# A change to a kernel

A Trainium2 kernel in Tile. Each change is traced through the code before it is run; then its result is given, and at the end why.

## The inputs

From the reference program:

~~~python
D_MODEL = 2048
BATCH = 1
SEQ = 512
DEPTH = 1
ATT_HEADS = 16
ATT_KV_HEADS = 2
HEAD_DIM = 64
ATT_WIDTH = ATT_HEADS * HEAD_DIM
KV_WIDTH = ATT_KV_HEADS * HEAD_DIM
GROUP = ATT_HEADS // ATT_KV_HEADS
WINDOW = 128
BLOCK = 128
ROT_DIM = HEAD_DIM // 4
ROPE_THETA = 500000.0
HG_HEADS = 8
HG_EXPAND = 128
HG_HEAD_V = 128
HG_F_WIDTH = HG_HEADS * HG_EXPAND
HG_V_WIDTH = HG_HEADS * HG_HEAD_V
CHUNK = 64
N_LB = DEPTH + 1
FFN_HIDDEN = ((8 * D_MODEL // 3 + 255) // 256) * 256
N_MOD = 6
IN_COLS = ATT_WIDTH + 2 * KV_WIDTH + 2 * HG_F_WIDTH + 2 * HG_V_WIDTH + 2 * D_MODEL
EPS = 1e-6
kernel_name = "hybrid_swa_sink_hgrn2_gated_block"
_drawn_inputs = setup_inputs
def setup_inputs(seed: int = 0) -> dict:
    key = jax.random.key(seed)
    ks = jax.random.split(key, 20)
    f32 = jnp.float32
    nrm = lambda k, shape, scale: (jax.random.normal(k, shape, f32) * scale)
    gain = lambda k, shape: 1.0 + 0.05 * jax.random.normal(k, shape, f32)
    offsets = jax.random.randint(ks[2], (BATCH, 1), 0, 4096, dtype=jnp.int32)
    positions = (offsets + jnp.arange(SEQ, dtype=jnp.int32)[None, :]).astype(jnp.int32)
    return {
        "x": nrm(ks[0], (BATCH, SEQ, D_MODEL), 1.0),
        "c": nrm(ks[1], (BATCH, D_MODEL), 1.0),
        "positions": positions,
        "w_ada": nrm(ks[3], (DEPTH, D_MODEL, N_MOD * D_MODEL), 0.5 * D_MODEL ** -0.5),
        "b_ada": nrm(ks[4], (DEPTH, N_MOD * D_MODEL), 0.02),
        "g_pre_mix": gain(ks[5], (DEPTH, D_MODEL)),
        "g_post_mix": gain(ks[6], (DEPTH, D_MODEL)),
        "g_pre_ffn": gain(ks[7], (DEPTH, D_MODEL)),
        "g_post_ffn": gain(ks[8], (DEPTH, D_MODEL)),
        "w_in": nrm(ks[9], (DEPTH, D_MODEL, IN_COLS), D_MODEL ** -0.5),
        "attn_sinks": nrm(ks[10], (DEPTH, ATT_HEADS), 1.0),
        "w_attn_proj": nrm(ks[11], (DEPTH, ATT_WIDTH, D_MODEL), ATT_WIDTH ** -0.5),
        "hg_lower_bounds": nrm(ks[12], (N_LB, HG_F_WIDTH), 0.5),
        "hg_norm": gain(ks[13], (DEPTH, HG_HEAD_V)),
        "w_hgrn_proj": nrm(ks[14], (DEPTH, HG_V_WIDTH, D_MODEL), HG_V_WIDTH ** -0.5),
        "w_out": nrm(ks[15], (DEPTH, D_MODEL, D_MODEL), D_MODEL ** -0.5),
        "w_ffn_in": nrm(ks[16], (DEPTH, D_MODEL, 2 * FFN_HIDDEN), D_MODEL ** -0.5),
        "w_ffn_out": nrm(ks[17], (DEPTH, FFN_HIDDEN, D_MODEL), FFN_HIDDEN ** -0.5),
    }
def setup_inputs(seed=0):
    import zlib
    import numpy as np
    out = dict(_drawn_inputs(seed))
    spreads = {}
    factors = {'g_post_ffn': 2.677, 'attn_sinks': 5.022, 'hg_lower_bounds': 4.117, 'hg_norm': 3.365}
    for name, (base, spread) in spreads.items():
        noise = np.random.default_rng([zlib.crc32(name.encode()), seed]).standard_normal(out[name].shape)
        drawn = base * np.exp(spread * noise) if base else spread * noise
        out[name] = __import__('jax').numpy.asarray(drawn.astype(out[name].dtype))
    for name, factor in factors.items():
        out[name] = (out[name] * factor).astype(out[name].dtype)
    return out
~~~

## The kernel

This version passes the check below. Parts that the changes do not touch are left out, as marked.

~~~python
import math
from contextlib import ExitStack
import concourse.bass as bass
import concourse.tile as tile
from concourse import mybir
from concourse._compat import with_exitstack
F32 = mybir.dt.float32
F32R = mybir.dt.float32r
I32 = mybir.dt.int32
AF = mybir.ActivationFunctionType
ALU = mybir.AluOpType
AX = mybir.AxisListType
P = 128
S = 512
NTB = S // P
D = 2048
KC = D // P
HID = 5632
HC = HID // P
HG = 8
EPS = 1e-6
LEVELS = (32, 16, 8, 4, 2, 1, 64)
GRP = 4
NGRP = HC // GRP
DVE_KC = 4
MAGIC = 12582912.0
TWO_PI = 2.0 * math.pi
C1 = 6.28125
C2 = 0.0019350051879882812
C3 = TWO_PI - C1 - C2
PI_DOWN = 3.1415925
FIRST = {"ident": P, "ones": P, "c": KC, "gpre": 2 * KC, "bada": 2 * KC}
REST = {"amask": 256, "hmask": 6 * 32, "sink": 16, "lb": 2 * HG, "hgain": 1, "invf": 8}
class _Background:
    def __init__(self):
        self.waiting, self.live, self.now, self.width = [], [], 0, 2
    def add(self, chain):
        task = [chain, 0]
        self.waiting.append(task)
        return task
    def _step(self, task):
        try:
            task[1] = self.now + (next(task[0]) or 1)
        except StopIteration:
            self.live.remove(task)
            task[0] = None
    def tick(self):
        self.now += 1
        while self.waiting and len(self.live) < self.width:
            task = self.waiting.pop(0)
            task[1] = self.now
            self.live.append(task)
        for task in self.live:
            if task[1] <= self.now:
                self._step(task)
                return
    def finish(self, tasks=None):
        while (self.live or self.waiting) if tasks is None else any(t[0] is not None for t in tasks):
            self.tick()
@with_exitstack
def kernel_body(
    ctx: ExitStack,
    tc: tile.TileContext,
    x: bass.AP,
    first_c: bass.AP,
    rest_c: bass.AP,
    pos: bass.AP,
    ada_r: bass.AP,
    ada_l: bass.AP,
    bada_l: bass.AP,
    g_post: bass.AP,
    w_qa: bass.AP,
    w_kv: bass.AP,
    w_ih: bass.AP,
    w_hg: bass.AP,
    w_gate: bass.AP,
    w_ap: bass.AP,
    w_hp: bass.AP,
    w_out: bass.AP,
    w_fi: bass.AP,
    w_fo: bass.AP,
    out: bass.AP,
):
    nc = tc.nc
    bg = _Background()
    ctx.enter_context(tc.manual_schedule(engines={mybir.EngineType.PE}))
    PSUM = bass.MemoryType.PSUM
    const = ctx.enter_context(tc.tile_pool(name="const", bufs=1))
    actx = ExitStack()
    actp = actx.enter_context(tc.tile_pool(name="actp", bufs=1))
    staging = ExitStack()
    stage = staging.enter_context(tc.tile_pool(name="stage", bufs=3))
    dram = ctx.enter_context(tc.tile_pool(name="dram", bufs=1, space=bass.MemoryType.DRAM))
    banks = ExitStack()
    psum = {
        "acc": banks.enter_context(tc.tile_pool(name="psa", bufs=5, space=PSUM)),
        "bg": banks.enter_context(tc.tile_pool(name="psb", bufs=3, space=PSUM)),
    }
    def acc_bank():
        return psum["acc"].tile([P, 512], F32, name="acc", tag="acc")
    def bg_bank():
        return psum["bg"].tile([P, 512], F32, name="bg", tag="bg" if psum["bg"] is not psum["acc"] else "acc")
    ahead = [20]
    def load_w(ap, width=1024):
        with tc.high_priority(offset=ahead[0]):
            raw = stage.tile([P, 1024], F32, name="wraw", tag="wraw")
            hi = stage.tile([P, 1024], F32R, name="whi", tag="whi")
            lo = stage.tile([P, 1024], F32R, name="wlo", tag="wlo")
            nc.sync.dma_start(raw[:, :width], ap)
            nc.scalar.copy(out=hi[:, :width], in_=raw[:, :width])
            nc.vector.tensor_tensor(
                out=lo[:, :width], in0=raw[:, :width], in1=hi[:, :width].bitcast(F32), op=ALU.subtract
            )
        return hi, lo
    def split(hi, lo, src):
        nc.scalar.copy(out=hi, in_=src)
        nc.vector.tensor_tensor(out=lo, in0=src, in1=hi.bitcast(F32), op=ALU.subtract)
    def mm3(pt, a, b, first, last):
        (ahi, alo), (bhi, blo) = a, b
        nc.tensor.matmul(pt, lhsT=ahi, rhs=bhi, start=first, stop=False)
        nc.tensor.matmul(pt, lhsT=ahi, rhs=blo, start=False, stop=False)
        nc.tensor.matmul(pt, lhsT=alo, rhs=bhi, start=False, stop=last)
    def tblock(wap, idx, xs, tok=slice(0, S)):
        pt = acc_bank()[:, tok]
        nk = len(xs)
        for half in range(nk // 8):
            whi, wlo = load_w(wap[idx * (nk // 8) + half])
            for j in range(8):
                k = half * 8 + j
                cs = slice(j * P, (j + 1) * P)
                mm3(pt, (whi[:, cs], wlo[:, cs]), (xs[k][0][:, tok], xs[k][1][:, tok]), k == 0, k == nk - 1)
                if j % 2:
                    bg.tick()
        return pt
    def nunit(wap, idx0, xs, evac, tbs=range(NTB)):
        pts = {tb: acc_bank() for tb in tbs}
        nk = len(xs)
        for t in range(nk // 2):
            whi, wlo = load_w(wap[idx0 + t])
            for tb in tbs:
                ts_ = slice(tb * P, (tb + 1) * P)
                for j in range(2):
                    k = 2 * t + j
                    cs = slice(j * 512, (j + 1) * 512)
                    mm3(pts[tb], (xs[k][0][:, ts_], xs[k][1][:, ts_]), (whi[:, cs], wlo[:, cs]),
                        k == 0, k == nk - 1)
                if t == nk // 2 - 1:
                    evac(tb, pts[tb])
                bg.tick()
    apair = [(actp.tile([P, 2, S], F32R, name=f"ahi{k}"), actp.tile([P, 2, S], F32R, name=f"alo{k}")) for k in range(KC // 2)]
    acts = [(apair[k // 2][0][:, k % 2], apair[k // 2][1][:, k % 2]) for k in range(KC)]
    right = ExitStack()
    vp = right.enter_context(tc.tile_pool(name="vp", bufs=1, side="right"))
    first = const.tile([P, sum(FIRST.values())], F32, name="first")
    rest = vp.tile([P, sum(REST.values())], F32, name="rest")
    pos_i = vp.tile([P, NTB], I32, name="pos_i")
# ... lines 157 to 170 left out
    ab = const.tile([P, 2, 2, KC], F32, name="ab")
    def rstd(ss, n, width, pool):
        r = pool.tile([P, width], F32, name="rstd", tag="rstd", bufs=2)
        nc.vector.tensor_scalar(out=r, in0=ss, scalar1=1.0 / n, scalar2=EPS, op0=ALU.mult, op1=ALU.add)
        nc.scalar.activation(out=r, in_=r, func=AF.Sqrt)
        nc.vector.reciprocal(out=r, in_=r)
        return r
    lb = const.tile([P, HG], F32, name="lb")
    oml = const.tile([P, HG], F32, name="oml")
    cos_t = const.tile([P, NTB, 8], F32, name="cos_t")
    sin_t = const.tile([P, NTB, 8], F32, name="sin_t")
    def prep_tables(pool):
        mx = pool.tile([P, HG], F32, name="lbm")
        e = pool.tile([P, 2, HG], F32, name="lbe")
        nc.vector.tensor_tensor(out=mx, in0=lbr[:, 0], in1=lbr[:, 1], op=ALU.max)
        for i in range(2):
            nc.vector.tensor_tensor(out=e[:, i], in0=lbr[:, i], in1=mx, op=ALU.subtract)
        nc.scalar.activation(out=e, in_=e, func=AF.Exp)
        nc.vector.tensor_tensor(out=mx, in0=e[:, 0], in1=e[:, 1], op=ALU.add)
        nc.vector.reciprocal(out=mx, in_=mx)
        nc.vector.tensor_tensor(out=lb, in0=e[:, 0], in1=mx, op=ALU.mult)
        nc.vector.tensor_scalar(out=oml, in0=lb, scalar1=-1.0, scalar2=1.0, op0=ALU.mult, op1=ALU.add)
        pf = pool.tile([P, NTB], F32, name="posf")
        ang = pool.tile([P, NTB, 8], F32, name="ang")
        n = pool.tile([P, NTB, 8], F32, name="angn")
        nc.vector.tensor_copy(pf, pos_i)
        for tb in range(NTB):
            nc.vector.tensor_scalar(out=ang[:, tb], in0=invf, scalar1=pf[:, tb:tb + 1], scalar2=None, op0=ALU.mult)
        for m in (4096.0, 1.0):
            nc.vector.tensor_scalar(out=n, in0=ang, scalar1=1.0 / (m * TWO_PI), scalar2=MAGIC,
                                    op0=ALU.mult, op1=ALU.add)
            nc.vector.tensor_scalar(out=n, in0=n, scalar1=MAGIC, scalar2=None, op0=ALU.subtract)
            for cc in (C1, C2, C3):
                nc.vector.scalar_tensor_tensor(out=ang, in0=n, scalar=-m * cc, in1=ang,
                                               op0=ALU.mult, op1=ALU.add)
        nc.vector.tensor_scalar(out=ang, in0=ang, scalar1=PI_DOWN, scalar2=-PI_DOWN, op0=ALU.min, op1=ALU.max)
        nc.scalar.activation(out=sin_t, in_=ang, func=AF.Sin)
        nc.scalar.activation(out=n, in_=ang, func=AF.Sin, scale=0.5)
        nc.vector.tensor_tensor(out=n, in0=n, in1=n, op=ALU.mult)
        nc.vector.tensor_scalar(out=cos_t, in0=n, scalar1=-2.0, scalar2=1.0, op0=ALU.mult, op1=ALU.add)
    def ada_acc(pool, tiles, kcs, width, bias_row, bufs):
        acc = pool.tile([P, 512], F32, name="adaacc", tag="adaacc", bufs=2)
        nc.vector.memset(acc[:, :width], 0.0)
        nc.gpsimd.dma_start(acc[0:1, :width], bias_row)
        kc = 0
        for ap in tiles:
            t = pool.tile([P, 2048], F32, name="ada", tag="ada", bufs=bufs)
            nc.sync.dma_start(t, ap)
            for j in range(kcs):
                nc.vector.scalar_tensor_tensor(
                    out=acc[:, :width], in0=t[:, j * width:(j + 1) * width], scalar=c_sb[:, kc:kc + 1],
                    in1=acc[:, :width], op0=ALU.mult, op1=ALU.add)
                kc += 1
        return acc
    hT = acts
    q0_banks = [acc_bank() for _ in range(NTB)]
    v_half = [vp.tile([P, NTB, 512], F32, name=f"v{i}") for i in range(2)]
    left = ExitStack()
    kvp = left.enter_context(tc.tile_pool(name="kvp", bufs=1))
    kv = [kvp.tile([P, 512], F32, name=f"kv{i}") for i in range(2)]
    with tc.tile_pool(name="ramp", bufs=1, reuse_waits="tile") as rp:
        xt = rp.tile([P, NTB, D], F32, name="xt")
        ss = rp.tile([P, NTB], F32, name="ss")
        for tb in range(NTB):
            nc.sync.dma_start(xt[:, tb], x[tb * P:(tb + 1) * P])
        nc.sync.dma_start(rest, rest_c)
        nc.sync.dma_start(pos_i, pos)
        c_pad = rp.tile([P, KC, 32], F32, name="c_pad")
        nc.vector.memset(c_pad, 0.0)
        nc.vector.tensor_copy(c_pad[:, :, 0], c_sb)
        nc.vector.tensor_scalar(out=bada1[:, 0], in0=bada1[:, 0], scalar1=1.0, scalar2=None, op0=ALU.add)
        for tb in range(NTB):
            nc.scalar.activation(out=v_half[1].rearrange("p n v -> p (n v)"), in_=xt[:, tb], func=AF.Square, accum_out=ss[:, tb:tb + 1])
            r = rstd(ss[:, tb:tb + 1], D, 1, rp)
            nc.vector.tensor_scalar(out=xt[:, tb], in0=xt[:, tb], scalar1=r, scalar2=None, op0=ALU.mult)
        weights = {}
        def ada_block(k):
            pm = bg_bank()
            part = rp.tile([P, 256], F32, name="part", tag="part", bufs=2)
            for t in range(2):
                wt = rp.tile([P, 2048], F32, name="ada", tag="ada", bufs=4)
                nc.sync.dma_start(wt, ada_r[2 * k + t])
                for j in range(8):
                    kc, g = 8 * t + j, j % 4
                    w = wt[:, j * 256:(j + 1) * 256]
                    if kc == 0:
                        nc.vector.tensor_scalar(out=part, in0=w, scalar1=c_sb[:, 0:1], scalar2=None, op0=ALU.mult)
                    elif kc < DVE_KC:
                        nc.vector.scalar_tensor_tensor(out=part, in0=w, scalar=c_sb[:, kc:kc + 1], in1=part,
                                                       op0=ALU.mult, op1=ALU.add)
                    else:
                        nc.tensor.matmul(pm[32 * g:32 * g + 32, 0:256], lhsT=c_pad[:, kc], rhs=w,
                                         start=(kc < DVE_KC + 4), stop=(kc >= 12), tile_position=(0, 32 * g))
            nc.vector.tensor_tensor(out=part, in0=part, in1=pm[:, 0:256], op=ALU.add)
            return pm, part
        def make_h(k, pm, part):
            for i in range(2):
                nc.tensor.matmul(pm[:, 256 + i:257 + i], lhsT=part[:, i * P:(i + 1) * P], rhs=ones[:, 0:1], start=True, stop=True)
            pt = bg_bank()
            for tb in range(NTB):
                nc.tensor.transpose(pt[:, tb * P:(tb + 1) * P], xt[:, tb, k * P:(k + 1) * P], ident)
            nc.vector.tensor_scalar(out=ab[:, 0, 0, k:k + 1], in0=pm[:, 256:257], scalar1=bada1[:, 0, k:k + 1],
                                    scalar2=gpre[:, 0, k:k + 1], op0=ALU.add, op1=ALU.mult)
            nc.vector.tensor_tensor(out=ab[:, 0, 1, k:k + 1], in0=pm[:, 257:258], in1=bada1[:, 1, k:k + 1], op=ALU.add)
            h = rp.tile([P, S], F32, name="h", tag="h", bufs=2)
            nc.scalar.activation(out=h, in_=pt, func=AF.Identity, scale=ab[:, 0, 0, k:k + 1], bias=ab[:, 0, 1, k:k + 1])
            split(acts[k][0], acts[k][1], h)
        def q_part(k):
            if k % 2 == 0:
                weights["q"] = load_w(w_qa[k // 2])
            qhi, qlo = weights["q"]
            cs = slice((k % 2) * 512, (k % 2) * 512 + 512)
            for tb in range(NTB):
                ts_ = slice(tb * P, (tb + 1) * P)
                mm3(q0_banks[tb], (acts[k][0][:, ts_], acts[k][1][:, ts_]), (qhi[:, cs], qlo[:, cs]), k == 0, k == KC - 1)
        def v_part(k):
            vhi, vlo = load_w(w_ih[k // 2])
            for tb in range(NTB):
                ts_ = slice(tb * P, (tb + 1) * P)
                pv = acc_bank() if tb % 2 == 0 else bg_bank()
                for j in range(2):
                    xh = acts[k - 1 + j]
                    cs = slice(j * 512, j * 512 + 512)
                    mm3(pv, (xh[0][:, ts_], xh[1][:, ts_]), (vhi[:, cs], vlo[:, cs]), j == 0, j == 1)
                dst = v_half[0][:, tb]
                if k == 1:
                    nc.vector.tensor_copy(dst, pv)
                else:
                    nc.vector.tensor_tensor(out=dst, in0=dst, in1=pv, op=ALU.add)
        def kv_part(t):
            whi, wlo = load_w(w_kv[t])
            for half in range(2):
                pk = acc_bank() if half == 0 else bg_bank()
                for i in range(2):
                    tb = 2 * half + i
                    ts_ = slice(tb * P, (tb + 1) * P)
                    for j in range(4):
                        xh = acts[4 * t + j]
                        cs = slice(j * 256, j * 256 + 256)
                        mm3(pk[:, i * 256:i * 256 + 256], (xh[0][:, ts_], xh[1][:, ts_]), (whi[:, cs], wlo[:, cs]),
                            i == 0 and j == 0, i == 1 and j == 3)
                if t == 0:
                    nc.vector.tensor_copy(kv[half], pk)
                else:
                    nc.vector.tensor_tensor(out=kv[half], in0=kv[half], in1=pk, op=ALU.add)
        for k in range(KC + 1):
            if k < KC:
                pm, part = ada_block(k)
            if k > 0:
                q_part(k - 1)
            if k < KC:
                make_h(k, pm, part)
            if k > 0 and k % 2 == 0:
                v_part(k - 1)
            if k > 0 and k % 4 == 0:
                kv_part(k // 4 - 1)
            if k == 4:
                prep_tables(rp)
    ahead[0] = 120
    o_dram = dram.tile([HG, P, S], F32, name="o_dram")
    hp = right.enter_context(tc.tile_pool(name="hgw", bufs=1, side="right"))
    def project(hd):
        pq = tblock(w_hg, hd * 3, hT)
        q = hp.tile([P, S], F32, name="q", tag="q", bufs=4)
        nc.scalar.activation(out=q, in_=pq, func=AF.Sigmoid)
        nc.vector.tensor_tensor(out=q, in0=q, in1=pq, op=ALU.mult)
        pf = tblock(w_hg, hd * 3 + 1, hT)
        f = hp.tile([P, S], F32, name="f", tag="f")
        nc.scalar.activation(out=f, in_=pf, func=AF.Sigmoid)
        nc.vector.tensor_scalar(out=f, in0=f, scalar1=oml[:, hd:hd + 1], scalar2=lb[:, hd:hd + 1],
                                op0=ALU.mult, op1=ALU.add)
        key = hp.tile([P, S], F32, name="key", tag="key", bufs=4)
        nc.vector.tensor_scalar(out=key, in0=f, scalar1=-1.0, scalar2=1.0, op0=ALU.mult, op1=ALU.add)
        nc.scalar.activation(out=f, in_=f, func=AF.Ln)
        b = hp.tile([P, S], F32, name="b", tag="b", bufs=4)
        for tb in range(NTB):
            ts_ = slice(tb * P, (tb + 1) * P)
            nc.vector.tensor_tensor_scan(out=b[:, ts_], data0=ones, data1=f[:, ts_], initial=0.0, op0=ALU.mult, op1=ALU.add)
        return q, key, b
    gates = {}
    def project_g(hd):
        pg = tblock(w_hg, hd * 3 + 2, hT)
        gates[hd] = hp.tile([P, S], F32, name="sg", tag="sg", bufs=3)
        nc.scalar.activation(out=gates[hd], in_=pg, func=AF.Sigmoid)
    def recur(hd, q, key, b):
        bc = b.rearrange("p (n t) -> p n t", t=P)
        vh = v_half[hd // 4][:, :, (hd % 4) * P:(hd % 4 + 1) * P]
        kd = xp.tile([P, 3, P], F32, name="kd", tag="kd", bufs=2)
        nc.vector.tensor_tensor(out=kd, in0=bc[:, 0:3, P - 1:P].broadcast_to([P, 3, P]), in1=bc[:, 0:3], op=ALU.subtract)
        nc.scalar.activation(out=kd, in_=kd, func=AF.Exp)
        nc.vector.tensor_tensor(out=kd, in0=kd, in1=key.rearrange("p (n t) -> p n t", t=P)[:, 0:3], op=ALU.mult)
        qe = xp.tile([P, S], F32, name="qe", tag="qe", bufs=2)
        nc.scalar.activation(out=qe, in_=b, func=AF.Exp)
        ebl = xp.tile([P, NTB], F32, name="ebl", tag="ebl", bufs=2)
        nc.vector.tensor_copy(ebl, qe.rearrange("p (n t) -> p n t", t=P)[:, :, P - 1])
        nc.vector.tensor_tensor(out=qe, in0=qe, in1=q, op=ALU.mult)
        X = xp.tile([P, 7, S], F32, name="X", tag="X", bufs=2)
        for li, m in enumerate(LEVELS):
            bv = b.rearrange("p (n a m) -> p n a m", a=2, m=m)
            xv = X[:, li].rearrange("p (n a m) -> p n a m", a=2, m=m)
            nb = S // (2 * m)
            ref = bv[:, :, 0, m - 1:m].broadcast_to([P, nb, m])
            nc.vector.tensor_tensor(out=xv[:, :, 0], in0=ref, in1=bv[:, :, 0], op=ALU.subtract)
            nc.vector.tensor_tensor(out=xv[:, :, 1], in0=bv[:, :, 1], in1=ref, op=ALU.subtract)
        nc.scalar.activation(out=X, in_=X, func=AF.Exp)
        yield 7 if hd else 10
        pk = bg_bank()
        for tb in range(3):
            nc.tensor.transpose(pk[:, tb * P:(tb + 1) * P], kd[:, tb], ident)
        kdn = xp.tile([P, 3, P], F32, name="kdn", tag="kdn", bufs=2)
        nc.scalar.copy(out=kdn, in_=pk[:, 0:384].rearrange("p (n t) -> p n t", t=P))
        for li, m in enumerate(LEVELS):
            xv = X[:, li].rearrange("p (n a m) -> p n a m", a=2, m=m)
            nc.vector.tensor_tensor(out=xv[:, :, 0], in0=xv[:, :, 0],
                                    in1=key.rearrange("p (n a m) -> p n a m", a=2, m=m)[:, :, 0], op=ALU.mult)
            nc.vector.tensor_tensor(out=xv[:, :, 1], in0=xv[:, :, 1],
                                    in1=q.rearrange("p (n a m) -> p n a m", a=2, m=m)[:, :, 1], op=ALU.mult)
        yield 3
        pu = bg_bank()
        for tb in range(3):
            nc.tensor.matmul(pu[:, tb * P:(tb + 1) * P], lhsT=kdn[:, tb], rhs=vh[:, tb], start=True, stop=True)
        st = xp.tile([P, 3, P], F32, name="st", tag="st", bufs=2)
        nc.scalar.copy(out=st[:, 0], in_=pu[:, 0:P])
        for tb in (1, 2):
            nc.vector.scalar_tensor_tensor(out=st[:, tb], in0=st[:, tb - 1], scalar=ebl[:, tb:tb + 1],
                                           in1=pu[:, tb * P:(tb + 1) * P], op0=ALU.mult, op1=ALU.add)
        yield 5
        sct = scT[hd % 2]
        for tb in range(NTB):
            t0 = tb * P
            pb = bg_bank()
            psv = pb[:, 0:192].rearrange("p (l t) -> p l t", t=32)
            for li in range(6):
                for a in range(4):
                    sub = slice(t0 + 32 * a, t0 + 32 * a + 32)
                    lhs, rhs = (X[:, li + 1, sub], X[:, li + 1, sub]) if li < 5 else (key[:, sub], q[:, sub])
                    nc.tensor.matmul(psv[32 * a:32 * a + 32, li], lhsT=lhs, rhs=rhs, start=True, stop=True,
                                     tile_position=(0, 32 * a))
            for a in (0, 2):
                nc.tensor.matmul(pb[32 * a:32 * a + 32, 192:224], lhsT=X[:, 0, t0 + 32 * a:t0 + 32 * a + 32],
                                 rhs=X[:, 0, t0 + 32 * a + 32:t0 + 32 * a + 64], start=True, stop=True, tile_position=(0, 32 * a))
            nc.tensor.matmul(pb[0:64, 256:320], lhsT=X[:, 6, t0:t0 + 64], rhs=X[:, 6, t0 + 64:t0 + P], start=True, stop=True)
            pm = xp.tile([P, 6, 32], F32, name="pm", tag="tmp", bufs=2)
            nc.vector.tensor_tensor(out=pm, in0=psv, in1=hmask, op=ALU.mult)
            for a in range(4):
                rows = slice(32 * a, 32 * a + 32)
                nc.vector.tensor_reduce(out=sct[rows, tb, 32 * a:32 * a + 32], in_=pm[rows].rearrange("p l t -> p t l"),
                                        axis=AX.X, op=ALU.add)
# ... lines 419 to 425 left out
        ss = xp.tile([P, NTB], F32, name="hss", tag="hss", bufs=2)
        on = xp.tile([P, NTB, P], F32, name="hon", tag="hon", bufs=2)
# ... lines 428 to 439 left out
        oT = xp.tile([P, S], F32, name="oT", tag="tmp", bufs=2)
# ... lines 441 to 443 left out
    a_dram = dram.tile([8, P, S], F32, name="a_dram")
    def rope(pool, t, tb, nh):
        cs = cos_t[:, tb].unsqueeze(1).broadcast_to([P, nh, 8])
        sn = sin_t[:, tb].unsqueeze(1).broadcast_to([P, nh, 8])
        tmp = pool.tile([P, 4, 8, 8], F32, name="ropet", tag="ropet", bufs=1)
        t1, t2 = t[:, :, 0:8], t[:, :, 8:16]
        nc.vector.tensor_tensor(out=tmp[:, 0, :nh], in0=t1, in1=cs, op=ALU.mult)
        nc.vector.tensor_tensor(out=tmp[:, 1, :nh], in0=t2, in1=sn, op=ALU.mult)
        nc.vector.tensor_tensor(out=tmp[:, 2, :nh], in0=t2, in1=cs, op=ALU.mult)
        nc.vector.tensor_tensor(out=tmp[:, 3, :nh], in0=t1, in1=sn, op=ALU.mult)
        nc.vector.tensor_tensor(out=t1, in0=tmp[:, 0, :nh], in1=tmp[:, 1, :nh], op=ALU.subtract)
        nc.vector.tensor_tensor(out=t2, in0=tmp[:, 2, :nh], in1=tmp[:, 3, :nh], op=ALU.add)
    with tc.tile_pool(name="attw", bufs=1, reuse_waits="tile") as ap_:
        kT = ap_.tile([P, 4, S], F32R, name="kT")
        def prep_k(tb):
            src = kv[tb // 2][:, (tb % 2) * 256:(tb % 2) * 256 + 256]
            kn = ap_.tile([P, 2, 64], F32, name="kn", tag="kn", bufs=2)
            nc.scalar.copy(out=kn, in_=src[:, 0:P].rearrange("p (g d) -> p g d", g=2))
            rope(ap_, kn, tb, 2)
            ks = ap_.tile([P, 2, 2, 2, 64], F32R, name="ks", tag="qT", bufs=3)
# ... lines 464 to 468 left out
            for i in range(2):
                for g in range(2):
                    sl = slice((2 * i + g) * P, (2 * i + g + 1) * P)
                    nc.tensor.transpose(pt[:, sl], ks[:, i, g].bitcast(F32).rearrange("p a d -> p (a d)"), ident)
            nc.scalar.copy(out=kT[:, :, tb * P:(tb + 1) * P], in_=pt.rearrange("p (j t) -> p j t", j=4))
        def evac_q(tb, pt):
            qn = ap_.tile([P, 8, 64], F32, name="qn", tag="qn", bufs=4)
            nc.scalar.mul(qn, pt.rearrange("p (h d) -> p h d", h=8), 0.125)
            rope(ap_, qn, tb, 8)
            return qn
        def attend4(g, tb, half, qn):
            h0 = g * 8 + half * 4
            qs = ap_.tile([P, 4, 2, 64], F32R, name="qs", tag="qs", bufs=3)
            split(qs[:, :, 0], qs[:, :, 1], qn[:, half * 4:half * 4 + 4])
            yield 3
            qT = ap_.tile([P, 4, P], F32R, name="qT", tag="qT", bufs=3)
# ... lines 485 to 490 left out
            sb = ap_.tile([P, 4, 256], F32, name="sc", tag="sc", bufs=3)
            m, negm, den, es = (ap_.tile([P, 4], F32, name=nm, tag=nm, bufs=3) for nm in ("m", "negm", "den", "es"))
# ... lines 493 to 517 left out
            for kb in range(k0 // P, 2):
# ... lines 519 to 521 left out
                pT = ap_.tile([P, 512], F32, name="pT", tag="pT", bufs=3)
# ... lines 523 to 531 left out
            at = ap_.tile([P, 2, P], F32, name="at", tag="at", bufs=1)
            nc.scalar.copy(out=at, in_=po[:, 0:256].rearrange("p (j t) -> p j t", j=2))
            nc.gpsimd.dma_start(a_dram[h0 // 2:h0 // 2 + 2, :, tb * P:(tb + 1) * P].rearrange("j p t -> p j t"), at)
        def attend(g, tb, qn):
            return [bg.add(attend4(g, tb, half, qn)) for half in range(2)]
# ... lines 537 to 543 left out
        def ev_q(tb, pt):
            bg.finish(tasks[tb])
            late.extend(attend(1, tb, evac_q(tb, pt)))
# ... lines 547 to 554 left out
    with tc.tile_pool(name="xp", bufs=1, side="right", reuse_waits="tile") as xp:
        scT = [xp.tile([P, NTB, P], F32, name=f"scT{i}") for i in range(2)]
# ... lines 557 to 559 left out
        def ev_v(tb, pt):
            nc.scalar.copy(out=v_half[1][:, tb], in_=pt)
        nunit(w_ih, 8, hT, ev_v)
        for hd in range(4, HG):
            bg.finish(tasks[hd - 4:hd - 3])
# ... lines 565 to 575 left out
    x1_dram = dram.tile([S, D], F32, name="x1_dram")
    G1p = ExitStack()
    G1 = G1p.enter_context(tc.tile_pool(name="g1", bufs=1, reuse_waits="tile")).tile([P, D], F32, name="G1")
    g2_dram = dram.tile([P, D], F32, name="g2_dram")
    with tc.tile_pool(name="mrg", bufs=1, reuse_waits="tile") as mp:
        def reload(src):
            pairs = []
            with tc.high_priority(offset=200):
                for i in range(0, 8, 2):
                    raw = stage.tile([P, 1024], F32, name="wraw", tag="wraw")
                    nc.sync.dma_start(raw.rearrange("p (a t) -> p a t", a=2), src[i:i + 2].rearrange("a p t -> p a t"))
                    for a in range(2):
                        hh = (mp.tile([P, S], F32R, name=f"bhi{i + a}", tag=f"bhi{i + a}"),
                              mp.tile([P, S], F32R, name=f"blo{i + a}", tag=f"blo{i + a}"))
                        split(hh[0], hh[1], raw[:, a * S:(a + 1) * S])
                        pairs.append(hh)
            return pairs
        def late_ada(pool, i, post):
# ... lines 594 to 596 left out
            if i < 8:
                for j in range(4):
                    nc.tensor.matmul(pm[:, j:j + 1], lhsT=acc[:, j * P:(j + 1) * P], rhs=ones[:, 0:1], start=True, stop=True)
                if i < 4:
                    ks = slice(4 * i, 4 * i + 4)
                    nc.vector.scalar_tensor_tensor(out=ab[:, 1, 0, ks], in0=pm[:, 0:4], scalar=1.0,
                                                   in1=gpre[:, 1, ks], op0=ALU.add, op1=ALU.mult)
                else:
                    ks = slice(4 * i - 16, 4 * i - 12)
                    nc.vector.tensor_copy(ab[:, 1, 1, ks], pm[:, 0:4])
            else:
                nc.tensor.matmul(pm, lhsT=ones, rhs=acc, start=True, stop=True)
                sl = slice((i % 4) * 512, (i % 4) * 512 + 512)
                dst = post[:, sl]
                if i >= 12:
                    dst = pool.tile([P, 512], F32, name="g2p", tag="g2p", bufs=2)
# ... lines 613 to 621 left out
        m1 = [mp.tile([P, S], F32, name=f"m1_{i}") for i in range(KC)]
        def gate(pg):
            sg = mp.tile([P, S], F32, name="sgm", tag="sgm", bufs=6)
            nc.scalar.activation(out=sg, in_=pg, func=AF.Sigmoid)
            return sg
# ... lines 627 to 629 left out
        sgs.append(gate(tblock(w_gate, 5, hT)))
        for dc in range(KC):
            py = tblock(w_ap, dc, attn)
            nc.vector.tensor_tensor(out=m1[dc], in0=sgs.pop(0), in1=py, op=ALU.mult)
            if dc % 3 != 2:
                bg.add(late_ada(mp, next(pieces), G1))
            if dc + 6 < KC + 4:
                sgs.append(gate(tblock(w_gate, dc + 6, hT)))
        sgs.append(gate(tblock(w_gate, KC + 4, hT)))
        om = reload(o_dram)
        for dc in range(KC):
            if 5 <= dc + 4 < KC:
                sgs.append(gate(tblock(w_gate, KC + dc + 4, hT)))
            py = tblock(w_hp, dc, om)
            sg = sgs.pop(0)
            nc.vector.tensor_tensor(out=sg, in0=sg, in1=py, op=ALU.mult)
            nc.vector.tensor_tensor(out=m1[dc], in0=m1[dc], in1=sg, op=ALU.add)
            if dc % 2 == 0 and dc < 10:
                bg.add(late_ada(mp, next(pieces), G1))
        bg.finish()
        for k in range(KC):
            split(acts[k][0], acts[k][1], m1[k])
    f_dram = dram.tile([7, NGRP, P, 1024], F32, name="f_dram")
    fftx, hidx, rightB, leftA = ExitStack(), ExitStack(), ExitStack(), ExitStack()
    fft = []
    ccp = hidx.enter_context(tc.tile_pool(name="ccp", bufs=1, side="right", reuse_waits="tile"))
    nb = rightB.enter_context(tc.tile_pool(name="nrmb", bufs=1, side="right", reuse_waits="tile"))
    na = leftA.enter_context(tc.tile_pool(name="nrma", bufs=1, reuse_waits="tile"))
    y1 = [nb.tile([P, 2, D], F32, name=f"y1_{half}") for half in range(2)]
    ssq = nb.tile([P, 2, NTB, 4], F32, name="ssq")
    ss = nb.tile([P, 2, NTB], F32, name="ssn")
    junk = [na.tile([P, 512], F32, name=f"junk{i}") for i in range(2)]
    xrs = [na.tile([P, D], F32, name=f"xr{i}") for i in range(2)]
    G1b = na.tile([P, D], F32, name="G1b")
    nc.gpsimd.dma_start(G1b, G1)
    def norm1(tb):
# ... lines 666 to 669 left out
        for n in range(2):
            sl = slice(n * 1024, (n + 1) * 1024)
            nc.vector.scalar_tensor_tensor(out=xr[:, sl], in0=yt[:, sl], scalar=r, in1=xr[:, sl], op0=ALU.mult, op1=ALU.add)
            nc.scalar.activation(out=yt[:, sl], in_=xr[:, sl], func=AF.Square, accum_out=ssq[:, 1, tb, n:n + 1])
# ... lines 674 to 677 left out
    def rows(half, c):
        return y1[half][:, :, 2 * c * P:(2 * c + 2) * P].rearrange("p i (k t) -> p k i t", k=2)
    def turn(half, c):
        pt = bg_bank().rearrange("p (k i t) -> p k i t", k=2, i=2)
        for kk in range(2):
            k = 2 * c + kk
            for i in range(2):
                nc.tensor.transpose(pt[:, kk, i], y1[half][:, i, k * P:(k + 1) * P], ident)
        for kk in range(2):
            k = 2 * c + kk
            nc.scalar.activation(out=rows(half, c)[:, kk], in_=pt[:, kk], func=AF.Identity, scale=ab[:, 1, 0, k:k + 1],
                                 bias=ab[:, 1, 1, k:k + 1])
    def places(pair, half):
        return [t[:, :, half * 256:half * 256 + 256].rearrange("p k (i t) -> p k i t", i=2) for t in pair]
    def to_h2_first(wait):
        yield wait
        for c in range(8):
            turn(0, c)
            split(*places(apair[c], 0), rows(0, c))
            yield 2
    def to_h2_second(wait):
        yield wait
        def fplace(c, a):
            return [t[:, a].rearrange("p k (i t) -> p k i t", i=2) for t in fx[c]]
# ... lines 702 to 725 left out
    def form(i, kp):
        if i in (1, 5):
            src, sl = acts[kp], slice(0, 256) if i == 1 else slice(256, 512)
        elif i in (2, 4):
            src, sl = acts[kp + 8], slice(0, 256) if i == 2 else slice(256, 512)
        else:
            a = {6: 0, 7: 1, 3: 2}[i]
            return fx[kp // 2][0][:, a, kp % 2], fx[kp // 2][1][:, a, kp % 2]
        return src[0][:, sl], src[1][:, sl]
    for half in range(2):
        tbs = (2 * half, 2 * half + 1)
        for n in range(4):
            def ev(tb, pt, n=n):
                sl = slice(n * 512, (n + 1) * 512)
                nc.scalar.activation(out=junk[tb % 2], in_=pt, func=AF.Square, accum_out=ssq[:, 0, tb, n:n + 1])
                nc.vector.tensor_tensor(out=y1[tb // 2][:, tb % 2, sl], in0=G1b[:, sl], in1=pt, op=ALU.mult)
            nunit(w_out, n * 8, acts, ev, tbs)
        if half == 1:
            bg.finish()
# ... lines 745 to 753 left out
    psum["acc"] = banks.enter_context(tc.tile_pool(name="psu", bufs=6, space=PSUM, reuse_waits="tile"))
    psum["bg"] = banks.enter_context(tc.tile_pool(name="psv", bufs=2, space=PSUM, reuse_waits="tile"))
    upx = ExitStack()
    ffs = upx.enter_context(tc.tile_pool(name="ffs", bufs=1, reuse_waits="tile"))
    ffx = upx.enter_context(tc.tile_pool(name="ffx", bufs=1, reuse_waits="tile"))
    fx = [(ffx.tile([P, 3, 2, 256], F32R, name=f"fxh{c}"), ffx.tile([P, 3, 2, 256], F32R, name=f"fxl{c}")) for c in range(4)]
    ffw = upx.enter_context(tc.tile_pool(name="ffw", bufs=1, reuse_waits="tile"))
    bg.add(to_h2_second(5))
    def wtile(pool, ap, tag, bufs):
        t = pool.tile([P, 1024], F32, name=tag, tag=tag, bufs=bufs)
        nc.sync.dma_start(t, ap)
        return t
    def wsplit(pool, src):
        hi = pool.tile([P, 1024], F32R, name="bhi", tag="bhi", bufs=3)
        lo = pool.tile([P, 1024], F32R, name="blo", tag="blo", bufs=3)
        split(hi, lo, src)
        return hi, lo
    def sub(out, a, b):
        nc.vector.tensor_tensor(out=out, in0=a, in1=b, op=ALU.subtract)
    def weight_form(i, c, load, kept, keep):
        def plus(out, a, b):
            nc.vector.tensor_tensor(out=out, in0=a, in1=b, op=ALU.add)
# ... lines 776 to 804 left out
    def joined_form(i, c, load, quad, kept):
        def join(t, kh, nh):
            nc.gpsimd.dma_start(t, quad(kh, nh, c), accum_op=ALU.add)
            return t
        with tc.high_priority(offset=80):
            if i in (5, 6, 4):
                if c not in kept:
                    kept[c] = load(0, 0, c, "t")
                return join(kept[c], *{5: (0, 1), 6: (1, 1), 4: (1, 0)}[i])
            t = load(*{3: (1, 1), 7: (0, 1)}[i], c, "b")
            return join(t, 1, 1) if i == 7 else t
    def mm_unit(bank, a, b, kk, first, last):
        cs = slice(kk * 512, (kk + 1) * 512)
        for tb in range(2):
            ts_ = slice(tb * P, (tb + 1) * P)
            (ahi, alo), (bhi, blo) = a, b
            kw = dict(skip_group_check=True)
            nc.tensor.matmul(bank[tb], lhsT=ahi[:, ts_], rhs=bhi[:, cs], start=first, stop=False, **kw)
            nc.tensor.matmul(bank[tb], lhsT=ahi[:, ts_], rhs=blo[:, cs], start=False, stop=False, **kw)
            nc.tensor.matmul(bank[tb], lhsT=alo[:, ts_], rhs=bhi[:, cs], start=False, stop=last, **kw)
    def up_product(j, i, st, keep=True):
        last = j == NGRP - 1
# ... lines 827 to 830 left out
        def quad(kh, nh, c):
            return w_fi[((j * 2 + kh) * 2 + nh) * 4 + c]
        def load(kh, nh, c, tag):
            return wtile(ffs, quad(kh, nh, c), "bq", 10)
        for c in range(4):
            with tc.high_priority(offset=ahead[0]):
                if j < 2 and i not in (1, 2):
                    b = wsplit(ffw, joined_form(i, c, load, quad, st["kept"]))
                else:
                    b = wsplit(ffw, weight_form(i, c, load, st["kept"], keep))
            for kk in range(2):
                mm_unit(bank, form(i, 2 * c + kk), b, kk, bool(fresh) and c == 0 and kk == 0, c == 3 and kk == 1)
                bg.tick()
        def copy(sign=1.0):
            t = ccp.tile([P, 2, 512], F32, name="cc", tag="cc", bufs=2) if i in (1, 4) else fft[0].tile([P, 2, 512], F32, name="cd", tag="cd", bufs=2)
            for tb in range(2):
                if sign < 0:
                    nc.scalar.mul(t[:, tb], bank[tb], sign)
                else:
                    nc.scalar.copy(out=t[:, tb], in_=bank[tb])
            return t
        def add(t, op=ALU.add):
            for tb in range(2):
                nc.vector.tensor_tensor(out=t[:, tb], in0=t[:, tb], in1=bank[tb], op=op)
# ... lines 855 to 862 left out
        elif i == 2:
            add(st["c11"])
            nc.scalar.activation(out=st["c11"], in_=st["c11"], func=AF.Silu)
        elif i == 4 and last:
            st["c21"] = copy()
        elif i == 7:
            add(st["c22"])
        if i == (7 if last else 4):
# ... lines 871 to 874 left out
            else:
                sg = fft[0].tile([P, 2, 512], F32, name="cd", tag="cd", bufs=2)
# ... lines 877 to 881 left out
        st["done"].add(i)
        if i in (2, 3) and {2, 3} <= st["done"]:
            nc.vector.tensor_tensor(out=st["c11"], in0=st["c11"], in1=st["c12"], op=ALU.mult)
            bg.add(hid_turn(st, 0, st["c11"]) if j < NGRP - 1 else hid_last(j, st))
    def hid_turn(st, half, hid):
        yield 6
        ht = fft[0].tile([P, 4, 256], F32, name=f"ht{half}", tag=f"ht{half}")
        st["ht", half] = ht
        for b in range(2):
            pt = bg_bank().rearrange("p (a t) -> p a t", a=2)
            for a in range(2):
                for tb in range(2):
                    nc.tensor.transpose(pt[:, a, tb * P:(tb + 1) * P], hid[:, tb, (2 * b + a) * P:(2 * b + a + 1) * P], ident)
            nc.scalar.copy(out=ht[:, 2 * b:2 * b + 2], in_=pt)
            yield 1
    def hid_forms(j, st):
# ... lines 898 to 900 left out
        def tmp():
            return fft[0].tile([P, 2, 256], F32, name="sraw", tag="sraw", bufs=3)
        def put(i, src):
            fs = fft[0].tile([P, 2, 2, 256], F32R, name="fs", tag="fs", bufs=2)
            split(fs[:, 0], fs[:, 1], src)
            nc.gpsimd.dma_start(f_dram[i - 1, j], fs.bitcast(F32).rearrange("p h m t -> p (h m t)"))
# ... lines 907 to 923 left out
    def hid_last(j, st):
        yield from hid_turn(st, 0, st["c11"])
        yield from hid_forms(j, st)
    def group():
        return {"kept": {}, "done": set()}
# ... lines 929 to 934 left out
    fft.append(fftx.enter_context(tc.tile_pool(name="fft", bufs=1, side="right", reuse_waits="tile")))
    for j in range(NGRP):
        st = sts.get(j) or group()
        for i in (5, 6, 3, 7, 4) if j < 2 else (1, 5, 6, 3, 7, 2, 4) if j < NGRP - 1 else (1, 2, 5, 6, 4, 7, 3):
            up_product(j, i, st, keep=not (i == 2 and j == NGRP - 1))
    upx.close()
    actx.close()
    banks.close()
    banks = ExitStack()
    psum["acc"] = psum["bg"] = banks.enter_context(tc.tile_pool(name="psd", bufs=8, space=PSUM, reuse_waits="tile"))
    dnx, drx = ExitStack(), ExitStack()
    dlw = dnx.enter_context(tc.tile_pool(name="dlw", bufs=1, reuse_waits="tile"))
    dlf = dnx.enter_context(tc.tile_pool(name="dlf", bufs=1, reuse_waits="tile"))
    dlt = dnx.enter_context(tc.tile_pool(name="dlt", bufs=1, reuse_waits="tile"))
    def quarter(half, nh, cg, tb):
        return y2[2 * half + tb][:, nh * 1024 + cg * 512:nh * 1024 + cg * 512 + 512]
    where = {"c11": (0, 0), "c12": (0, 1), "c21": (1, 0), "c22": (1, 1)}
    put_to = {1: "c11", 2: "c11", 6: "c12", 3: "c12", 5: "c22", 7: "c22", 4: "c21"}
    def finish_part(tb, col, lo, hi):
        yt, sl = y2[tb], slice(lo, hi)
        jk = dr.tile([P, 1024], F32, name="jk", tag="jk", bufs=1)
        nc.scalar.activation(out=jk[:, :hi - lo], in_=yt[:, sl], func=AF.Square, accum_out=ss3[:, tb, col:col + 1])
        nc.vector.tensor_tensor(out=yt[:, sl], in0=yt[:, sl], in1=G2[:, sl], op=ALU.mult)
    def finish_rows(tb):
        ts_ = slice(tb * P, (tb + 1) * P)
        ssum = dr.tile([P, 1], F32, name="ssum", tag="ssum", bufs=2)
        nc.vector.tensor_reduce(out=ssum, in_=ss3[:, tb], axis=AX.X, op=ALU.add)
        r = rstd(ssum, D, 1, dr)
        for n in range(4):
            sl = slice(n * 512, (n + 1) * 512)
            nc.vector.scalar_tensor_tensor(out=y2[tb][:, sl], in0=y2[tb][:, sl], scalar=r, in1=xr2[tb % 2][:, sl], op0=ALU.mult, op1=ALU.add)
            if n % 2:
                sl = slice(n * 512 - 512, (n + 1) * 512)
                nc.sync.dma_start(out[ts_, sl], y2[tb][:, sl])
    def residual(tb):
        nc.gpsimd.dma_start(xr2[tb % 2], x1_dram[tb * P:(tb + 1) * P])
    def later(i):
        yield 4
        for tb in range(2):
            if i == 1:
                finish_part(tb, 0, 0, 1024)
            elif i == 3:
                finish_part(tb, 1, 1024, 2048)
                finish_rows(tb)
                residual(2 + tb)
            else:
                finish_part(2 + tb, 0, 1024, 2048)
            yield 2
    for part, js in enumerate((range(0, 6), range(6, NGRP))):
        kept, bank = {}, {}
        for i in ((1, 5, 6, 3, 7, 2, 4) if part == 0 else (2, 1, 5, 6, 3, 7, 4)):
            end = part == 1 and i == 4
            chain = {1: "x", 6: "x", 7: "x", 4: "x" if part == 0 else "w", 5: "y", 3: "y", 2: "z"}[i]
            fresh = chain not in bank
# ... lines 989 to 991 left out
            def quad(kh, nh, c):
                return w_fo[((c[1] * 2 + kh) * 2 + nh) * NGRP + c[0]]
            def load(kh, nh, c, tag):
                return wtile(dlt if tag == "t" else dlq, quad(kh, nh, c), "tq" if tag == "t" else "bq",
                             12 if tag == "t" else 15)
            def evict(cg, tb):
                dst, src = quarter(*where[put_to[i]], cg, tb), bank[chain][cg][tb]
                if part == 0 and i == 5:
                    nc.scalar.mul(dst, src, -1.0)
                elif part == 0 and i in (1, 6, 4):
                    nc.scalar.copy(out=dst, in_=src)
                else:
                    nc.vector.tensor_tensor(out=dst, in0=dst, in1=src, op=ALU.subtract if i in (5, 3) else ALU.add)
                if part == 1 and i == 7:
                    dst = quarter(1, 0, cg, tb)
                    nc.vector.tensor_tensor(out=dst, in0=dst, in1=src, op=ALU.add)
            for j, cg in [(j, cg) for cg in range(2) for j in js] if end else [(j, cg) for j in js for cg in range(2)]:
                with tc.high_priority(offset=ahead[0]):
                    if j not in fas:
                        fas[j] = dlf.tile([P, 2, 2, 256], F32R, name="fa", tag="fa", bufs=6)
                        nc.gpsimd.dma_start(fas[j].bitcast(F32).rearrange("p h m t -> p (h m t)"), f_dram[i - 1, j])
                    b = wsplit(dlw, weight_form(i, (j, cg), load, kept, i != 2 or part == 0))
                for kk in range(2):
                    mm_unit(bank[chain][cg], (fas[j][:, 0, kk], fas[j][:, 1, kk]), b, kk, fresh and j == js[0] and kk == 0,
                            j == js[-1] and kk == 1)
                    bg.tick()
                if end and j == js[-1]:
                    for tb in range(2):
                        evict(cg, tb)
# ... lines 1021 to 1023 left out
            if part == 0 and i == 1:
# ... lines 1025 to 1027 left out
                dlq = dnx.enter_context(tc.tile_pool(name="dlq", bufs=1, reuse_waits="tile"))
                dr = drx.enter_context(tc.tile_pool(name="dr", bufs=1, side="right", reuse_waits="tile"))
                y2 = [dr.tile([P, D], F32, name=f"y2_{tb}") for tb in range(NTB)]
                G2 = dr.tile([P, D], F32, name="G2")
                xr2 = [dr.tile([P, D], F32, name=f"xr2_{tb}") for tb in range(2)]
                ss3 = dr.tile([P, NTB, 3], F32, name="ss3")
# ... lines 1034 to 1037 left out
            if not end:
                for tb in range(2):
                    for cg in range(2):
                        evict(cg, tb)
                if part == 1 and i in (1, 3, 7):
                    bg.add(later(i))
    bg.finish()
# ... lines 1045 to 1047 left out
def _t_pack(w):
    k, n = w.shape
    return w.reshape(k // 1024, 8, P, n // P, P).transpose(3, 0, 2, 1, 4).reshape(-1, P, 1024)
def _n_pack(w):
    k, n = w.shape
    return w.reshape(k // 256, 2, P, n // 512, 512).transpose(3, 0, 2, 1, 4).reshape(-1, P, 1024)
def _layout(x, c, positions, w_ada, b_ada, g_pre_mix, g_post_mix, g_pre_ffn, g_post_ffn, w_in, attn_sinks,
# ... lines 1055 to 1060 left out
    bshift1, bscale1, bgate1, bshift2, bscale2, bgate2 = np.split(ba, 6)
    sr = np.concatenate([scale1.reshape(KC, P, KC, P), shift1.reshape(KC, P, KC, P)], axis=3)
    ada_r = sr.reshape(2, 8, P, KC, 256).transpose(3, 0, 2, 1, 4).reshape(2 * KC, P, 2048)
    late = np.concatenate([scale2, shift2, gate1, gate2], axis=1)
    ada_l = late.reshape(4, 4, P, 16, 512).transpose(3, 0, 2, 1, 4).reshape(64, P, 2048)
    bada_l = np.concatenate([bscale2, bshift2, bgate1, bgate2]).reshape(16, 512)
    def cols(v, n):
        return np.asarray(v).reshape(n, P).T
# ... lines 1069 to 1077 left out
    parts = {
        "ident": np.eye(P, dtype=np.float32),
        "ones": np.ones((P, P), np.float32),
        "c": cols(np.asarray(c)[0], KC),
        "gpre": np.concatenate([cols(g_pre_mix, KC), cols(g_pre_ffn, KC)], axis=1),
        "bada": np.concatenate([cols(bscale1, KC), cols(bshift1, KC)], axis=1),
        "amask": amask,
        "hmask": hmask.reshape(P, -1),
# ... lines 1086 to 1090 left out
    return {
# ... lines 1092 to 1101 left out
        "w_kv": np.concatenate([ka, va], axis=1).reshape(4, 4, P, 256).transpose(0, 2, 1, 3).reshape(4, P, 1024),
        "w_ih": _n_pack(ih),
        "w_hg": _t_pack(hg),
        "w_gate": _t_pack(np.concatenate([ga, gth], axis=1)),
# ... lines 1106 to 1111 left out
def kernel(**inputs):
# ... lines 1113 to 1117 left out
    for name, a in _layout(**inputs).items():
        a = np.ascontiguousarray(a)
        arrays[f"in_{name}_dram"] = a
        args.append(nc.dram_tensor(f"in_{name}_dram", a.shape, mybir.dt.from_np(a.dtype), kind="ExternalInput").ap())
    args.append(nc.dram_tensor("out_0_dram", (S, D), F32, kind="ExternalOutput").ap())
# ... lines 1123 to 1127 left out
~~~

## The check

Each version is built for the chip and then run in the instruction-level simulator with its race detector on. The run must end, and the outputs must be finite and agree with the reference within bounds. A version can fail by a data race, a semaphore race, a deadlock, NaN or inf, wrong values, a read of memory that it has not written, or a refusal by the build. The simulator fills memory that was never written with NaN and refuses most reads of bytes that still belong to an earlier tile. Tile gives a tile its slot at its first write; tiles of one tag take their slots in the order in which the code first writes them, while other ready work may be reordered; a deadlock over slots is found when the kernel is built. The race detector takes semaphore waits and drains, with what follows from them, as order. Queue order serves between TensorE's matmuls and transposes, except in the row-tile case below; on another engine it does not order a compute instruction's write after an earlier compute instruction's read, whatever the distance. It also counts as data races, when nothing orders them, two engines on one PSUM bank and 32-partition quadrant, reads included; two matmuls from different row tiles of one tiling mode into one bank and quadrant; and two Pool instructions in which different Q7 cores both read or both write the same 16 partitions, the cores being counted from each operand's start partition. A wait on an engine's compute instruction covers its earlier compute instructions. Most reads of SBUF or PSUM bytes last written under another tensor's name are refused, padding included.

## Change 1, to the kernel above

~~~diff
--- before.py
+++ after.py
@@ -22,7 +22,7 @@
 LEVELS = (32, 16, 8, 4, 2, 1, 64)
 GRP = 4
 NGRP = HC // GRP
-DVE_KC = 4
+DVE_KC = 8
 MAGIC = 12582912.0
 TWO_PI = 2.0 * math.pi
 C1 = 6.28125
@@ -284,16 +284,16 @@
                 ts_ = slice(tb * P, (tb + 1) * P)
                 mm3(q0_banks[tb], (acts[k][0][:, ts_], acts[k][1][:, ts_]), (qhi[:, cs], qlo[:, cs]), k == 0, k == KC - 1)
         def v_part(k):
-            vhi, vlo = load_w(w_ih[k // 2])
+            w = [load_w(w_ih[k // 2 - 1 + i]) for i in range(2)]
             for tb in range(NTB):
                 ts_ = slice(tb * P, (tb + 1) * P)
                 pv = acc_bank() if tb % 2 == 0 else bg_bank()
-                for j in range(2):
-                    xh = acts[k - 1 + j]
-                    cs = slice(j * 512, j * 512 + 512)
-                    mm3(pv, (xh[0][:, ts_], xh[1][:, ts_]), (vhi[:, cs], vlo[:, cs]), j == 0, j == 1)
+                for j in range(4):
+                    xh = acts[k - 3 + j]
+                    cs = slice((j % 2) * 512, (j % 2) * 512 + 512)
+                    mm3(pv, (xh[0][:, ts_], xh[1][:, ts_]), (w[j // 2][0][:, cs], w[j // 2][1][:, cs]), j == 0, j == 3)
                 dst = v_half[0][:, tb]
-                if k == 1:
+                if k == 3:
                     nc.vector.tensor_copy(dst, pv)
                 else:
                     nc.vector.tensor_tensor(out=dst, in0=dst, in1=pv, op=ALU.add)
@@ -320,10 +320,10 @@
                 q_part(k - 1)
             if k < KC:
                 make_h(k, pm, part)
-            if k > 0 and k % 2 == 0:
+            if k > 0 and k % 4 == 0:
                 v_part(k - 1)
-            if k > 0 and k % 4 == 0:
-                kv_part(k // 4 - 1)
+            if k > 2 and k % 4 == 2 or k == KC:
+                kv_part((k - 2) // 4 if k < KC else 3)
             if k == 4:
                 prep_tables(rp)
     ahead[0] = 120
~~~

### Trace

1. The diff, hunk by hunk.
 - `DVE_KC` goes from 4 to 8. It moves the split in `ada_block` between VectorE work on `part` and TensorE work on `pm[:, 0:256]` (tag `bg`).
 - `v_part` now holds two `load_w` results in `w` (tags `wraw`, `whi`, `wlo`, three slots each), loops `j` over 4, reads `acts[k - 3 + j]`, and copies into `v_half[0]` at `k == 3`.
 - The driver loop calls `v_part(k - 1)` when `k % 4 == 0`. It calls `kv_part` when `k > 2 and k % 4 == 2 or k == KC`, with index `(k - 2) // 4 if k < KC else 3`. This touches `w_kv`, `acts` and `kv`.

2. `DVE_KC`, vector side: does `part` start correctly? For t=0, kc runs 0 to 7. kc=0 goes through `tensor_scalar(out=part, ...)`, and kc=1 to 7 through `scalar_tensor_tensor` with `in1=part`. The first write precedes every read of `part`. The scalar `c_sb[:, kc:kc + 1]` is an SBUF column for every kc up to 7, and the operands keep their shapes. The name `DVE_KC` appears elsewhere in the printed lines only in the matmul flags.

3. `DVE_KC`, matmul side: does each column tile still open and close its sum? For t=1, kc = 8..15 and g = j % 4 = 0..3, 0..3. `start=(kc < DVE_KC + 4)` is true for 8..11, one per g. `stop=(kc >= 12)` is true for 12..15, one per g. Output partitions are 32g to 32g+31, so all 128 rows of columns 0..255 are opened. The Trainium skill's PSUM page states that the first matmul of a group clears bits per bank and written quadrant, so the four groups do not disturb each other. The tile positions share row 0 and differ only in column, so no two row tiles meet in one bank. The later sum `in1=pm[:, 0:256]` reads two products per element plus the eight in `part`. The chain totals 16 terms.

4. `v_part` indices. The calls carry k-1 = 3, 7, 11, 15.
 - At 3: tiles `w_ih[0]`, `w_ih[1]`, and acts 0..3.
 - At 7: tiles 2 and 3, acts 4..7.
 - At 15: 15 // 2 - 1 = 6, so tiles 6 and 7, acts 12..15.
 `_n_pack` puts rows 256t to 256t+255 into tile t as two 512-column halves, so `w[j // 2]` with column `(j % 2) * 512` pairs with `acts[k - 3 + j]`. The call for k-1=3 runs at loop k=4, after `make_h` has run for 0..4, so acts 0..3 are written. The call at k=16 follows `make_h(15)`. The first `dst` write is the copy at 3 for each tb, and the adds at 7, 11 and 15 follow it.

5. `v_part` banks and flags. `pv` comes from `acc_bank()` for tb 0 and 2. Four of the five `acc` slots are held by `q0_banks`, so one rotates, released by the VectorE evacuation of tb 0 before tb 2. Odd tb use `bg_bank()`, three slots. `start` is true at j=0 on the first of three matmuls and `stop` at j=3 on the last, so twelve matmuls form one group. Nothing else opens in that bank.

6. Could two simultaneous weight pairs exhaust the three stage slots? At k=4, the `q` pair was loaded in `q_part(2)` and last read in `q_part(3)`, which the PE code issues before `v_part(3)`. The two `v` loads occupy two slots, and the next load, in `q_part(4)`, comes after the v matmuls in code order. At k=16 the order is `q_part(15)`, two v loads, one kv load. Every `whi` and `wlo` slot a load needs is freed by earlier PE work, and a `wraw` slot by the copy and subtract of the load that holds it, so no cycle arises.

7. The `kv_part` schedule, run by hand. `k > 2 and k % 4 == 2` holds at k=6, 10, 14, and `k == KC` adds 16. The arguments are:
 - k=6: (6-2)//4 = 1.
 - k=10: 8//4 = 2.
 - k=14: 12//4 = 3.
 - k=16: 3.
 The sequence is 1, 2, 3, 3. Index 0 is never passed. The earlier loop passed 0, 1, 2, 3.

8. Question: are the activations present for `kv_part(1)` at k=6? It reads `xh = acts[4 * t + j]` for j=0..3, that is acts 4, 5, 6, 7. At loop k=6, `make_h(6, ...)` has just run, writing acts 6. `acts[7]` is written by `split(acts[k][0], acts[k][1], h)` only inside `make_h(7)`, one trip later. `acts[7]` is the second half of `apair[3]`: `apair[3][0][:, 1]` and `apair[3][1][:, 1]`. `acts[6]` has written the first half, so the tile has its slot, but the second half has no writer so far. Nothing else in the printed lines writes `apair` before that point. PE is placed under `manual_schedule`, and a dependency tracker follows program order, so the matmul at half=0, i=0, j=3 is a reader ahead of the write rather than a waiter for it.

9. Does anything rescue that read? `actp` is opened before `stage` and the later pools, and no printed earlier tile lived there, so the bytes are never-written memory rather than stale data. The matmul takes `xh[0][:, ts_]` as `lhsT`, and the simulator's fill is NaN there. The same happens at k=10 with acts 8..11 (11 missing) and at k=14 with acts 12..15 (15 missing). The k=16 call has its inputs, but it repeats index 3.

10. Question: who first writes `kv[half]`? `if t == 0: nc.vector.tensor_copy(kv[half], pk)` is the only plain write in the printed lines. Since t is never 0, the first access is `tensor_tensor(out=kv[half], in0=kv[half], in1=pk, op=ALU.add)` at k=6. It reads `kv[0]` and `kv[1]` before any write. This is a second read of memory that holds nothing, in the same trip and just after the matmuls of step 8.

11. Further consequence: even with clean contents the K and V sums would lack rows 0..511 of `w_kv` and would double-count block 3. That would be a wrong-values fault, but it lies behind the two unwritten reads.

12. Weighing. The `DVE_KC` change and the `v_part` merge hold up on indices, banks, flags and slots. The `kv_part` index does not: `(k - 2) // 4` gives 1 at k=6, so a matmul consumes `acts[7]` before its producer exists, and `kv` is added to before its first write. Both are fixed by program order and arise on every schedule. The forecast is a read of never-written memory. The nearest alternatives are the same event being reported as NaN, or a refusal at build over the unwritten `kv` tile; a data race is unlikely, since the tracked later write is ordered behind the read.

Verdict before the run: it reads memory that it has not written, or goes out of bounds (chance of passing: 2 in 100).

### Result

The version read memory that it had not written, or went out of bounds.

~~~text
RuntimeError: Attempt to read data for sbuf tensor ahi3_80 (id: 12) accessed memory that's uninitialized
~~~

## Trying a fix

Step 8 found this fault: ahi3 in the message is `apair[3][0]`, whose second half, `acts[7]`, `kv_part(1)` reads at k=6. Steps 7 and 10 give the index error behind it. The calls at k=6, 10 and 14 must pass 0, 1 and 2.

~~~diff
--- before.py
+++ after.py
@@ -324,5 +324,5 @@
                 v_part(k - 1)
             if k > 2 and k % 4 == 2 or k == KC:
-                kv_part((k - 2) // 4 if k < KC else 3)
+                kv_part((k - 6) // 4 if k < KC else 3)
             if k == 4:
                 prep_tables(rp)
~~~

The calls now pass 0, 1, 2 and 3 at k=6, 10, 14 and 16. They read `acts` up to 3, 7, 11 and 15, all written by then, and index 0 first copies into `kv`. No block repeats. What remains is what the first fault may have hidden: the left-out lines. The code order frees each slot before it is needed, so a pass is likely. Chance of passing: 92 in 100.

The patched version passed the check.

The run confirms the patch under the simulator, slots and left-out lines included; the patched version was not run on a chip. It cures the fault and adds no ordering. `DVE_KC = 8`, the merged `v_part` and the moved trips stay; block 0 now waits until k = 6, and `kv_part(3)` still shares trip 16 with `v_part`. Putting `kv_part` back on the trips with `k % 4 == 0` would also mend it, but would give up the move.

## Why change 1 failed

The rule that decides the case is that a version can fail by a read of memory that it has not written, here a matmul's operand; it comes from the check's description. In the starting kernel `kv_part(k // 4 - 1)` ran at k = 4, 8, 12 and 16, after `make_h` had written all four blocks that each call reads, and its index 0 came first. By the code's arithmetic a chip would be harmed too: it would use leftover SBUF contents, skip block 0 and add block 3 twice (not run).

The trace in hindsight. Steps 7 and 8 decided it, and both hold. The message bears out step 9: the bytes count as uninitialized, not as another tile's data. Step 10's second fault, the add into `kv[half]` with no earlier `t == 0` copy, lies behind the first and was not reached; the patched version lacks it, since index 0 now comes first at k = 6. The double count of step 11 is gone as well. The closings of steps 2 to 6 agree with the pass, which keeps `DVE_KC = 8` and the merged `v_part`.

To carry over. When a change moves a block-consuming call to other loop trips, list trip, index and highest input block for every call, and check that the producer has run, that index 0 (the initialising copy) comes first, and that each index occurs once.
